# A change to a kernel

A Trainium2 kernel in raw Bass. Each change is traced through the code before it is run; then its result is given, and at the end why.

## The inputs

From the reference program:

~~~python
D_MODEL = 1024
BATCH = 1
SEQ = 256
DEPTH = 1
ATT_Q_HEADS = 8
ATT_KV_HEADS = 2
ATT_HEAD_DIM = 64
WINDOW = 128
ATT_BLOCK = 128
GLA_HEADS = 4
GLA_DK = 64
GLA_DV = 128
GLA_GATE_RANK = 16
GLA_GATE_NORMALIZER = 16.0
GLA_CHUNK = 64
N_EXPERTS = 32
TOP_K = 4
D_EXPERT = 1024
SWIGLU_LIMIT = 7.0
SWIGLU_ALPHA = 1.702
MOE_BLOCK = 128
NORM_EPS = 1e-6
ATT_WIDTH = ATT_Q_HEADS * ATT_HEAD_DIM
ATT_KV_WIDTH = ATT_KV_HEADS * ATT_HEAD_DIM
GLA_K_WIDTH = GLA_HEADS * GLA_DK
GLA_V_WIDTH = GLA_HEADS * GLA_DV
MIX_WIDTH = ATT_WIDTH + GLA_V_WIDTH
IN_SPLITS = (ATT_WIDTH, ATT_KV_WIDTH, ATT_KV_WIDTH, GLA_K_WIDTH, GLA_K_WIDTH, GLA_V_WIDTH, GLA_V_WIDTH, GLA_GATE_RANK)
IN_WIDTH = 2 * ATT_WIDTH + 2 * ATT_KV_WIDTH + 2 * GLA_K_WIDTH + 2 * GLA_V_WIDTH + GLA_GATE_RANK - ATT_WIDTH
HEAD_DIM = 64
D_MIX = D_MODEL
RG_WIDTH = 3 * D_MIX // 8
HG_WIDTH = 3 * D_MIX // 8
SC_WIDTH = D_MIX - RG_WIDTH - HG_WIDTH
RG_HEADS = RG_WIDTH // HEAD_DIM
HG_HEADS = HG_WIDTH // HEAD_DIM
def setup_inputs(seed=0):
    out = dict(first_inputs(seed))
    for name, value in second_inputs(seed + 1).items():
        if name != "x":
            out[name + "_2"] = value
    for name, value in third_inputs(seed + 2).items():
        if name != "x":
            out[name + "_3"] = value
    return out
def setup_inputs(seed=0):
    import zlib
    import numpy as np
    out = dict(_drawn_inputs(seed))
    spreads = {}
    factors = {'rg_b_r_2': 8.0, 'rg_b_i_2': 5.813}
    for name, (base, spread) in spreads.items():
        noise = np.random.default_rng([zlib.crc32(name.encode()), seed]).standard_normal(out[name].shape)
        drawn = base * np.exp(spread * noise) if base else spread * noise
        out[name] = __import__('jax').numpy.asarray(drawn.astype(out[name].dtype))
    for name, factor in factors.items():
        out[name] = (out[name] * factor).astype(out[name].dtype)
    return out
~~~

## The kernel

This version passes the check below. Parts that the changes do not touch are left out, as marked.

~~~python
from contextlib import ExitStack
import numpy as np
import concourse.bass as bass
from concourse import mybir
F32 = mybir.dt.float32
F32R = mybir.dt.float32r
I32 = mybir.dt.int32
ALU = mybir.AluOpType
ACT = mybir.ActivationFunctionType
AX = mybir.AxisListType
MUL, ADD, SUB, MAX, MIN = ALU.mult, ALU.add, ALU.subtract, ALU.max, ALU.min
T = 256
DM = 1024
KC = 8
SLOT = 2048
NSLOT = 4
NP = 3
CAP = 64
NE = 32
# ... lines 20 to 22 left out
NFF = 11
NEG = -1e30
ALPHA = 4 ** 0.25
# ... lines 26 to 31 stand in the diff
EARLY = ("tri", "swa1", "iota", "ids", "idcol", "keyrow", "keycol", "ranks", "capof", "r64", "r128", "r256", "b32", "pick2", "fold")
def const_arrays():
    f32 = np.float32
    c = {}
    c["ident"] = np.eye(128, dtype=f32)
# ... lines 37 to 101 left out
        self.sem, self.n, self.value, self.known, self.total = sem, 0, {}, None, 1
# ... lines 103 to 114 left out
class Plan:
    def __init__(self, nc, ctx, A, out):
        self.nc, self.ctx, self.A, self.out = nc, ctx, A, out
        self.counts, self.t, self.n_tiles = {}, {}, 0
        self.V, self.plist = {}, {}
        self.ps = [ctx.enter_context(nc.psum_tensor(f"bank{i}", [128, 512], F32)) for i in range(8)]
        self.loads, self.units, self.raws, self.first = [], [], {}, {}
# ... lines 122 to 128 left out
    def cc(self, name):
        tile, a, n = CONST_COLS[name]
        return self.t[tile][:, a:a + n]
# ... lines 132 to 136 left out
        self.drains, self.held, self.before, self.of = {}, {}, {}, {}
# ... lines 138 to 144 left out
    def up(self, name, *key, frees=None, by=1):
        sem = self.sem(name)
        c = self.counts[name]
        c.n += by
        if key:
            if key in c.value:
                raise ValueError(f"{name} {key} twice")
            c.value[key] = c.n
        if frees is not None:
            self.drains[frees] = (name, c.n)
        return sem, by
    def at(self, name, *key):
        sem = self.sem(name)
        if not key:
            return sem, self.counts[name].n
        known = self.counts[name].known
        return sem, (1 if known is None else known[key])
    def total(self, name):
        return self.sem(name), self.counts[name].total
    def mark(self, name, *key):
        self.sem(name)
        self.counts[name].value[key] = self.counts[name].n
    def mm(self, *key):
        return self.at("mm_done", *key)
    def act(self, *key):
        return self.at("act_done", *key)
    def dve(self, *key):
        return self.at("dve_done", *key)
    def pool(self, *key):
        return self.at("pool_done", *key)
    def MM(self, *key):
        return self.up("mm_done", *key)
    def ACT(self, *key, frees=None):
        return self.up("act_done", *key, frees=frees)
    def DVE(self, *key, frees=None):
        return self.up("dve_done", *key, frees=frees)
    def POOL(self, *key):
        return self.up("pool_done", *key)
    def bank(self, e, *key, hold=False):
        b = self.rotation.pop(0)
        if not hold:
            self.rotation.append(b)
        old, self.held[b] = self.held.get(b), key
        self.of[key] = b
        if old is not None and self.known_drain is not None:
            name, value = self.known_drain[old]
            e.wait_ge(self.sem(name), value)
        return self.ps[b]
    def release(self, *key):
        self.rotation.append(self.of[key])
    def got(self, *key):
        return self.ps[self.of[key]]
    def unit(self, name, src, a, b):
# ... lines 198 to 203 left out
    def slot(self, j):
        src, a, b, _, _ = self.loads[j]
        return self.t["ring"][0:src.shape[0], j % NSLOT, 0:a * b].rearrange("p (a b) -> p a b", a=a)
    def landed(self, j):
        return self.sem(f"landed{j % NSLOT}"), 16 * (j // NSLOT + 1)
    def raw_at(self, name):
        j = self.raws[name][1]
        return self.slot(j), self.landed(j)
    def border(self, name):
        self.raws[name] = (len(self.raws),)
    def past(self, engine, name):
        self.behind[engine] = self.raws[name][0] + 1
    def half(self, which, u):
        j, a, b, _ = self.units[u]
# ... lines 218 to 221 left out
    def lo_at(self, u):
        return self.sem("lo_done"), u + 1
    def used(self, u):
        return self.sem("unit_done"), u + 1
# ... lines 226 to 228 left out
        return 4 * p + 2 * max(0, p - 1) + c
# ... lines 230 to 236 stand in the diff
        return self.sem("expert_used"), m + 1
    def may_split(self, engine, u, upto):
        return u < min(upto, len(self.units)) and self.units[u][3] <= self.behind[engine]
def met(k, e, *name, of=("mm_done", "unit_done", "act_done", "dve_done", "pool_done")):
    for flag in of:
        e.wait_ge(*k.at(flag, "meet", *name))
def meet(k, e, own, *name):
    for flag in own:
        k.mark(flag, "meet", *name)
    met(k, e, *name)
PE_, ACT_, DVE_, POOL_ = ("mm_done", "unit_done"), ("act_done",), ("dve_done",), ("pool_done",)
def split_act(k, e, upto):
    while k.may_split("act", k.next_hi, upto):
# ... lines 250 to 252 left out
        e.wait_ge(*k.landed(j))
        if u >= NP:
            e.wait_ge(*k.used(u - NP))
# ... lines 256 to 262 left out
def loads_sp(k, e, begin, end):
    for j in range(begin, end):
        src, a, b, _, _ = k.loads[j]
        if j >= NSLOT:
            _, _, _, flag, key = k.loads[j - NSLOT]
# ... lines 268 to 297 left out
def unit_mm(k, e, bank, u, xhi, xlo, tok=(), parts=None):
    _, kk, n, _ = k.units[u]
# ... lines 300 to 327 left out
        for i, bank in enumerate(banks):
# ... lines 329 to 335 left out
def upper_act(k, e, nm, gain, bias, hi, n=KC, key="hi", frees=False):
    for c in range(n):
# ... lines 338 to 340 left out
        inc = k.ACT(nm, key, c, frees=(nm, "turn", c // 2) if frees else None)
# ... lines 342 to 347 left out
def value_dve(k, e, nm, gain, bias, c, *key):
    x, src = k.t["x"][:, c, :], k.got(nm, "turn", c // 2)[:, c % 2 * 256:(c % 2 + 1) * 256]
    inc = k.DVE(*key, frees=(nm, "turn", c // 2))
# ... lines 351 to 359 left out
            e.tensor_tensor(pair(lo, i), two(k.got(nm, "turn", i)[:, :]), pair(hi, i).bitcast(F32), SUB).then_inc(*k.DVE(nm, "lo", i, frees=(nm, "turn", i)))
# ... lines 361 to 395 left out
        e.tensor_scalar(quarter(t["unit"], b, h), quarter(t["xa"], b, h), mv[:, b, 1:2], None, MUL).then_inc(*k.DVE(nm, "unit", b, h))
# ... lines 397 to 416 left out
def chain_dve(k, e, nm, src, row, then, frees=None):
# ... lines 418 to 421 left out
        e.tensor_tensor(quarter(t["unit"], b, h), src(b, h), row[:, h * 512:(h + 1) * 512], MUL).then_inc(*k.DVE(frees=frees and frees(b, h)))
# ... lines 423 to 496 left out
    bank = k.bank(e, nm)
# ... lines 498 to 516 left out
        bank = k.bank(e, nm, c)
# ... lines 518 to 560 left out
def decay_dve(k, e, nm, q, kk, g, n, S, between=None):
# ... lines 562 to 565 left out
    for li in range(10):
        if li < 8:
            h = LEVELS[li + 1]
            nb, r, v = decay_views(k, nm, n, h)
            P, E = v(k.t[f"{nm}P{r}"]), v(k.t[f"{nm}E{(li + 1) % 2}"])
            e.wait_ge(*k.dve())
            e.tensor_tensor(E, P, P[:, :, h - 1:h].to_broadcast([128, nb, 2 * h]), SUB).then_inc(*k.DVE(nm, "E", li + 1))
        if 0 < li < 9:
            h, i = LEVELS[li], li % 2
            nb, r, v = decay_views(k, nm, n, h)
            E = v(k.t[f"{nm}E{i}"])
# ... lines 577 to 599 left out
def decay_act(k, e, nm, between=None):
    for li in range(9):
        if li < 8:
            E = k.t[f"{nm}E{(li + 1) % 2}"]
# ... lines 604 to 650 left out
def lay_params(k, g, names, early, ctx):
    rows, where = 0, []
# ... lines 653 to 656 left out
    PT = k.sb(f"PT{g}", [128, nt * 128], F32, ctx)
    PR = [k.sb(f"PR{g}_{i}", [128, 128], F32, early) for i in range(nt)]
    moves = []
    for name, n, r0 in where:
        ap = flat_param(k.A, name)
        k.V[name] = PT[:, r0:r0 + (n + 127) // 128]
        done = 0
        while done < n:
# ... lines 665 to 669 left out
            else:
                moves.append((PR[ti][pr:pr + 1, 0:n - done], ap[done:n].rearrange("(r c) -> r c", r=1)))
                done = n
    k.plist[g] = (PT, PR, moves)
# ... lines 674 to 681 left out
def params_pe(k, e, g):
    e.wait_ge(*k.total(f"params{g}"))
    for i, t in enumerate(k.plist[g][1]):
        e.transpose(k.bank(e, "params", g, i)[:, 0:128], t, k.cc("ident")).then_inc(*k.MM("params", g, i))
def params_dve(k, e, g):
    PT, PR, _ = k.plist[g]
    for i in range(len(PR)):
        e.wait_ge(*k.mm("params", g, i))
        e.tensor_copy(PT[:, i * 128:(i + 1) * 128], k.got("params", g, i)[:, 0:128]).then_inc(*k.DVE("params", g, i, frees=("params", g, i)))
    k.mark("dve_done", "params", g)
def start_act(k, e):
    A, t, n = k.A, k.t, 128
# ... lines 694 to 698 left out
    A, t, n = k.A, k.t, 128
# ... lines 700 to 730 left out
def ada_units(k, which):
    W = wview(k.A["w_ada"][0])
    for i in which:
        for h in range(2):
            k.raw(("ada", i, h), W[:, 4 * h:4 * h + 4, i * 512:(i + 1) * 512], 4, 512, "mm_done", "ada", i, h)
def ada_pe(k, e, i):
    bank = k.bank(e, "ada", i)
    for h in range(2):
        u, landed = k.raw_at(("ada", i, h))
# ... lines 740 to 743 left out
        t.then_inc(*k.MM("ada", i, h))
def flip_pe(k, e, i):
    row = k.t[f"row{i % 2}"]
    if i in ROW_TILES:
        bank = k.bank(e, "gate", i)
        e.wait_ge(*k.act("ada", i))
        e.matmul(bank[:, :], k.t["pick"], row).then_inc(*k.MM("flip", i))
        return
    e.wait_ge(*k.act("ada", i))
    for j in range(4):
        t = e.matmul(k.mod_bank[:, 4 * i + j:4 * i + j + 1], row[:, j * 128:(j + 1) * 128], k.t["pick"][:, 0:1])
    t.then_inc(*k.MM("flip", i))
def ada_act(k, e, i):
    if i >= 2:
        e.wait_ge(*k.mm("flip", i - 2))
    e.wait_ge(*k.mm("ada", i, 1))
    e.activation(k.t[f"row{i % 2}"], k.got("ada", i)[:, :], ACT.Copy).then_inc(*k.ACT("ada", i, frees=("ada", i)))
    k.past("act", ("ada", i, 1))
def gate_row_act(k, e, i):
    n, j = ROW_TILES[i]
# ... lines 764 to 785 stand in the diff
def first_pe(k, e):
    k.mod_bank = k.bank(e, "mod", hold=True)
    e.wait_ge(*k.total("ident_in"))
    e.wait_ge(*k.total("c_in"))
    e.transpose(k.bank(e, "c")[:, 0:KC], k.t["c"], k.cc("ident")[0:KC, 0:KC]).then_inc(*k.MM("c"))
    e.wait_ge(*k.dve("c"))
    for i in range(4):
        ada_pe(k, e, i)
        if i == 0:
            params_pe(k, e, 0)
# ... lines 796 to 800 left out
def first_act(k, e):
    e.wait_ge(*k.mm("c"))
    e.activation(k.t["sc"], k.got("c")[:, 0:KC], ACT.Tanh, scale=0.5).then_inc(*k.ACT("c"))
# ... lines 804 to 808 left out
def first_dve(k, e):
    t = k.t
    e.wait_ge(*k.act("c"))
    silu_dve(k, e, t["sc"], k.got("c")[:, 0:KC], t["sc"], 1.0)
    k.mark("dve_done", "c")
    k.drains[("c",)] = ("dve_done", k.counts["dve_done"].n)
    rms_dve(k, e, "pre1")
    params_dve(k, e, 0)
    e.wait_ge(*k.mm("flip", 3))
    e.tensor_tensor(t["mod"][:, 0:16], k.mod_bank[:, 0:16], k.V["b_ada"][:, 0:16], ADD).then_inc(*k.DVE())
    e.wait_ge(*k.dve())
    e.scalar_tensor_tensor(t["s1"], t["mod"][:, 8:16], 1.0, k.V["g_pre_mix"], ADD, MUL).then_inc(*k.DVE("mod", 0))
    k.past("dve", ("ada", 3, 1))
    split_dve(k, e, k.first["w_in"] + 1)
    e.wait_ge(*k.dve())
def turned_pe(k, e):
    e.wait_ge(*k.total("b1_in"))
    e.wait_ge(*k.total("small_in"))
    bank = k.bank(e, "b1T")
    for j in range(8):
        for par in range(2):
# ... lines 830 to 843 stand in the diff
def in_unit_pe(k, e, n):
    t, g = k.t, IN_ORDER[n]
    unit_mm(k, e, k.bank(e, "w_in", n), k.first["w_in"] + n, t["m_hi"], t["m_lo"], [j for j in range(2) if 2 * g + j in W_IN_TOK])
def in_unit_act(k, e, n):
# ... lines 848 to 850 left out
    e.wait_ge(*k.used(u))
    bank = k.got("w_in", n)
    inc = k.ACT("in", n, frees=None if g in (2, 7, 8) else ("w_in", n))
    if g == 3:
        e.activation(flat(t["gq"]), bank[:, :], ACT.Copy, scale=0.125).then_inc(*inc)
    elif g == 4:
        e.activation(flat(t["gk"]), bank[:, :], ACT.Copy).then_inc(*inc)
    elif g == 9:
        e.activation(t["ga"], bank[0:16, 0:256], ACT.Copy).then_inc(*inc)
    elif g in (5, 6):
        h = 2 * (g - 5)
        e.activation(t["gv"][:, :, h:h + 2, :].rearrange("p b j c -> p j b c"),
                     bank[:, :].rearrange("p (j b c) -> p j b c", j=2, b=2), ACT.Copy).then_inc(*inc)
    elif g in (7, 8):
# ... lines 865 to 878 left out
def keys_dve(k, e):
    e.wait_ge(*k.act("v"))
    bank = k.got("w_in", 5)
    for half in range(2):
        src = bank[64 - half * 64:128 - half * 64, 0:256]
        inc = k.DVE("keys", frees=("w_in", 5)) if half else k.DVE()
# ... lines 885 to 889 left out
def mixer_pe(k, e):
    t, u0 = k.t, k.first["w_in"]
    tick = Ticks(k, e, ada_next_pe)
# ... lines 893 to 896 left out
    bank = k.bank(e, "gla", "gate")
# ... lines 898 to 919 left out
    tick(1)
    in_unit_pe(k, e, 9)
    swa_values_pe(k, e, 0)
    spread_pe(k, e, "glan", t["rr"], t["pick"])
    tick(1)
    swa_turn_pe(k, e, 1)
    tick(1)
    swa_values_pe(k, e, 1)
# ... lines 928 to 934 stand in the diff
        return 64, 31, "e0", "P64"
# ... lines 936 to 951 left out
def gla_sums_dve(k, e):
# ... lines 953 to 956 left out
    e.wait_ge(*k.total("const_in"))
    e.wait_ge(*k.dve())
    for l in range(3):
        r, mid, _, P = gla_views(k, l)
# ... lines 961 to 966 left out
def gla_less_dve(k, e, l):
    r, mid, E, P = gla_views(k, l)
    v = lambda a: a.rearrange("p (n h) -> p n h", h=r)
    P, E = v(k.t["gla" + P]), v(k.t["gla" + E])
    e.wait_ge(*k.dve())
    e.tensor_tensor(E, P, P[:, :, mid:mid + 1].to_broadcast([128, 512 // r, r]), SUB).then_inc(*k.DVE("gla", "E", l))
def gla_exp_act(k, e, l):
    t = k.t
    r, mid, E, _ = gla_views(k, l)
# ... lines 976 to 984 left out
def gla_times_dve(k, e, l):
    t = k.t
    r, mid, E, _ = gla_views(k, l)
    Q, K_, E = t[f"glaqe{l % 2}"], t[f"glake{l % 2}"], t["gla" + E]
# ... lines 989 to 1001 left out
def gla_keep_dve(k, e, l):
    S = k.t["S"]
# ... lines 1004 to 1006 left out
    for c in range(2):
        e.wait_ge(*k.mm("gla", "score", l, c))
        for par in range(2):
            key = ("gla", "score", l, c, par)
            bank, h = k.got(*key), 2 * c + par
            inc = k.DVE("gla", "keep", l, c, par, frees=key)
# ... lines 1013 to 1023 left out
        bank = k.bank(e, "gla", "out", h0)
        for h in (h0, h0 + 1):
            decay_out(k, e, t["S"], h, lambda b, h=h: t["gv"][:, b, h, :], bank[:, (h - h0) * 256:(h - h0 + 1) * 256], "gla", "out", h)
def mixer_act(k, e):
    t = k.t
    tick = Ticks(k, e, ada_next_act)
# ... lines 1030 to 1059 left out
    tick(1)
# ... lines 1061 to 1065 left out
    tick(1)
    in_unit_act(k, e, 9)
    swa_parts_act(k, e, 0)
# ... lines 1069 to 1076 stand in the diff
        e.wait_ge(*k.dve("mixed", i))
# ... lines 1078 to 1084 stand in the diff
    splits_dve(k, e, 4)
    splits_dve(k, e, 5)
    e.wait_ge(*k.mm("gla", "gate"))
    for j in range(2):
        e.tensor_scalar(t["g"][:, j, :], k.got("gla", "gate")[:, j * 256:(j + 1) * 256], k.V["b_gla_gate"][:, j:j + 1], None, ADD) \
            .then_inc(*(k.DVE("gla", "z", frees=("gla", "gate")) if j else k.DVE()))
    gla_sums_dve(k, e)
    gla_times_dve(k, e, 0)
    k.past("dve", ("ada", 4, 1))
# ... lines 1094 to 1128 left out
    row_gate_dve(k, e, "g1", "g1_in", 5)
    swa_turn_dve(k, e, 2)
    swa_parts_dve(k, e, 1)
    e.wait_ge(*k.mm("flip", 9))
    e.tensor_tensor(t["mod"][:, 24:40], k.mod_bank[:, 24:40], k.V["b_ada"][:, 24:40], ADD).then_inc(*k.DVE(frees=("mod",)))
    e.wait_ge(*k.dve())
    e.scalar_tensor_tensor(t["s2"], t["mod"][:, 32:40], 1.0, k.V["g_pre_ffn"], ADD, MUL).then_inc(*k.DVE())
    for i in (2, 3):
# ... lines 1137 to 1145 stand in the diff
def row_gate_dve(k, e, n, sem, last):
    g, rows = k.t[n], k.t["scrap"]
    e.wait_ge(*k.total(sem))
    e.wait_ge(*k.act("grow", last))
    e.tensor_tensor(g, g, rows[:, 0, :], ADD).then_inc(*k.DVE())
    e.wait_ge(*k.dve())
    e.tensor_tensor(g, g, rows[:, 1, :], MUL).then_inc(*k.DVE(n, "done"))
# ... lines 1153 to 1169 left out
        g, cc = gs[a // 2], a % 2
# ... lines 1171 to 1187 left out
def swa_exp_act(k, e, x):
# ... lines 1189 to 1192 left out
    for i in range(2 * w):
        par, a = divmod(i, w)
        inc = k.ACT(frees=("swa", "s", x, par)) if a == w - 1 else k.ACT()
        e.activation(t[f"sap{x % 2}"][:, i * nk:(i + 1) * nk], k.got("swa", "s", x, par)[:, a * nk:(a + 1) * nk], ACT.Exp,
                     bias=t[f"smx{x}"][:, i:i + 1], accum_out=t[f"ssm{x}"][:, i:i + 1]).then_inc(*inc)
# ... lines 1198 to 1209 left out
    e.tensor_tensor(k.t[f"sdg{x}"], over(k.cc("ident"), w), along(k.t[f"ssm{x}"][:, 0:w], 128), MUL).then_inc(*k.POOL("swa", "d", x))
# ... lines 1211 to 1214 left out
        bank = k.bank(e, "swa", "t", x, par)
# ... lines 1216 to 1233 left out
    bank = k.bank(e, "swa", "pv", x)
# ... lines 1235 to 1246 left out
def swa_parts_act(k, e, x):
    hi, src = swa_places(k, "m_hi", x)
    e.wait_ge(*k.used(k.first["w_in"] + 9))
    e.wait_ge(*k.mm("swa", "pv", x))
    e.activation(hi, src, ACT.Copy).then_inc(*k.ACT("swa", "hi", x))
def swa_parts_dve(k, e, x):
    hi, src = swa_places(k, "m_hi", x)
    lo, _ = swa_places(k, "m_lo", x)
    e.wait_ge(*k.act("swa", "hi", x))
    e.tensor_tensor(lo, src, hi.bitcast(F32), SUB).then_inc(*k.DVE("swa", "lo", x, frees=("swa", "pv", x)))
def mixer_out_pe(k, e):
    t = k.t
    acc = acc_banks(k, e, "w_out")
# ... lines 1260 to 1269 stand in the diff
    return lambda b, h: k.used(u) if b + h == 2 else k.mm(nm, "acc", b, h)
def mixer_out_act(k, e):
# ... lines 1272 to 1285 stand in the diff
            e.wait_ge(*k.mm("pre2", "turn", c // 2))
        value_dve(k, e, "pre2", t["s2"], t["mod"][:, 24:32], c, "pre2", "out", c)
def lay_start(k):
    with ExitStack() as c:
        k.sb("expert", [128, NEXP, 2 * SLOT], F32, c)
    k.sb("ring", [128, NSLOT, SLOT])
    k.sb("hi", [128, NP, SLOT], F32R)
    k.sb("lo", [128, NP, SLOT], F32R)
# ... lines 1294 to 1319 left out
    sb("sc", 128, KC), sb("c", KC, 128), sb("mod", 128, 48)
    for n in ("s1", "s2"):
        sb(n, 128, KC)
    sb("g1", 128, DM), sb("g2", 128, DM)
# ... lines 1324 to 1334 left out
def lay_mixer(k, c):
# ... lines 1336 to 1342 left out
    sb("S", 128, 4, 3, 128), sb("og", 128, 4, 256)
# ... lines 1344 to 1350 left out
    for i in range(2):
        k.t[f"glaqe{i}"], k.t[f"glake{i}"] = og[:, i * 512:(i + 1) * 512], k.t["g2"][:, i * 512:(i + 1) * 512]
# ... lines 1353 to 1360 left out
    W = wview(k.A["w_in"][0])
# ... lines 1362 to 1370 stand in the diff
UPS = [1 if slim else 2 for slim in SLIM]
OF = [[n for n, (q, _) in enumerate(GROUPS) if q == p] for p in range(NE)]
def route_pe(k, e):
    t = k.t
    bank = k.bank(e, "logits4")
    for c in range(KC):
        if c < 4:
            e.wait_ge(*k.act("pre2", "out", c))
        else:
            e.wait_ge(*k.dve("pre2", "out", c))
        q = 32 * (c % 4)
        m = e.matmul(bank[q:q + 32, 0:256], t["wr"][:, c, :], t["x"][:, c, :], start=c < 4, stop=c >= 4, skip_group_check=True)
    m.then_inc(*k.MM("logits4"))
    bank = k.bank(e, "logits")
    e.wait_ge(*k.act("logits4"))
    for b in range(2):
# ... lines 1387 to 1392 stand in the diff
    e.matmul(bank[:, 0:NE], tri, mask[:, 0, :])
# ... lines 1394 to 1396 left out
        e.matmul(bank[:, 2 * NE:3 * NE], one, mask[:, b, :], start=b == 0, stop=b == 1)
# ... lines 1398 to 1403 stand in the diff
    e.wait_ge(*k.dve("perm"))
# ... lines 1405 to 1410 stand in the diff
    if c == 0:
        bank = k.bank(e, "gT")
        e.wait_ge(*k.dve("gates"))
        for b in range(2):
            e.transpose(bank[0:NE, b * 128:(b + 1) * 128], t["gates"][:, b, :], k.cc("ident"))
        for b in range(2):
            m = e.transpose(bank[0:NE, (2 + b) * 128:(3 + b) * 128], t["posm"][:, b, :], k.cc("ident"))
        m.then_inc(*k.MM("gT"))
    elif c == 1:
        e.wait_ge(*k.act("gT"))
        e.wait_ge(*k.dve("caps"))
        bank = k.bank(e, "perm")
# ... lines 1423 to 1428 stand in the diff
                e.matmul(k.bank(e, "b2", b, hf)[:, :], t["gT"][:, b * 128:(b + 1) * 128], t["b2"][:, hf * 512:(hf + 1) * 512]).then_inc(*k.MM("b2", b, hf))
def route_act(k, e):
    t = k.t
    e.wait_ge(*k.mm("logits4"))
    e.activation(t["parts"], k.got("logits4")[:, 0:256], ACT.Copy).then_inc(*k.ACT("logits4", frees=("logits4",)))
# ... lines 1434 to 1445 stand in the diff
            e.activation(t["acc"][:, b, hf * 512:(hf + 1) * 512], k.got("b2", b, hf)[:, :], ACT.Copy).then_inc(*k.ACT("b2", b, hf, frees=("b2", b, hf)))
def route_dve(k, e):
    t = k.t
    L, mask, gates, st = t["L"], t["mask2"][:, :, 0:NE], t["gates"], t["st"]
    e.wait_ge(*k.mm("logits"))
    e.tensor_tensor(L, k.got("logits")[:, 0:2 * NE].rearrange("p (b e) -> p b e", b=2), over(t["br"], 2), ADD).then_inc(*k.DVE(frees=("logits",)))
    e.wait_ge(*k.dve())
    for b in range(2):
# ... lines 1454 to 1457 left out
    e.tensor_tensor(gates, L, t["best"][:, :, 0:1].to_broadcast([128, 2, NE]), SUB).then_inc(*k.DVE("gates", "less"))
# ... lines 1459 to 1468 left out
    bank = k.got("places")
# ... lines 1470 to 1504 left out
    bank = k.got("perm")[:, :].rearrange("p (i e) -> p i e", i=16)
# ... lines 1506 to 1531 left out
    bank = k.bank(e, "xs", n)
# ... lines 1533 to 1545 left out
    bank = k.bank(e, "xg", n)
# ... lines 1547 to 1551 left out
    bank = k.bank(e, "G", n)
# ... lines 1553 to 1594 left out
def bias_pe(k, e, p, banks):
    t = k.t
    for n in OF[p]:
        if SLIM[n]:
            for q in range(4):
                rows = slice(q % 2 * NE, (q % 2 + 1) * NE)
# ... lines 1601 to 1603 left out
        for j in range(2):
            rows = slice(j * NE, (j + 1) * NE)
# ... lines 1606 to 1617 left out
        bank = k.got("up", n, j)
        e.tensor_scalar(t[f"sx{j}"], bank[:, 0:512:2], 7.0, None, MIN).then_inc(*k.DVE("gate", "x", n, j))
        e.tensor_scalar(a[:, j * 256:(j + 1) * 256], bank[:, 1:512:2], 7.0, -7.0, MIN, MAX).then_inc(*k.DVE(frees=("up", n, j)))
# ... lines 1621 to 1623 left out
        e.scalar_tensor_tensor(t[f"sx{j}"], t[f"sh{j}"], 1.0, t[f"sx{j}"], ADD, MUL).then_inc(*k.DVE("gate", "half", n, j))
        e.wait_ge(*k.dve())
        e.scalar_tensor_tensor(o, o, 1.0, t[f"sx{j}"], ADD, MUL).then_inc(*(k.DVE("gate", n) if j == UPS[n] - 1 else k.DVE()))
def gate_act(k, e, n):
    for j in range(UPS[n]):
        before = [m for m in range(n) if UPS[m] > j]
# ... lines 1630 to 1634 left out
    bank = k.bank(e, "aT", n)
# ... lines 1636 to 1667 left out
def scatter_pe(k, e, n):
    t = k.t
    e.wait_ge(*k.act("Y", n))
    if SLIM[n]:
        for q in range(4):
            bank, rows = k.bank(e, "back", n, q), slice(q * 32, (q + 1) * 32)
# ... lines 1674 to 1699 left out
def experts_pe(k, e):
    for p in range(NE + 1):
        if p < NE:
            ups = {n: [k.bank(e, "up", n, j, hold=True) for j in range(UPS[n])] for n in OF[p]}
        for c in range(KC):
            if p < NE:
# ... lines 1706 to 1711 stand in the diff
            elif c == 3 and p >= 2:
                for n in OF[p - 2]:
                    scatter_pe(k, e, n)
            elif c == 4 and p + 1 < NE:
# ... lines 1716 to 1719 left out
            elif c == 6 and p + 1 < NE:
# ... lines 1721 to 1734 left out
    past = over_count(k, e)
    for n in OF[NE - 1]:
        scatter_pe(k, e, n)
    for flag in PE_:
        k.mark(flag, "meet", "experts")
    return past
def experts_act(k, e):
# ... lines 1742 to 1759 left out
    past = over_count(k, e)
    met(k, e, "experts", of=PE_)
    return past
def experts_dve(k, e):
# ... lines 1764 to 1769 left out
    for p in range(NE + 1):
        if p + 1 < NE:
            for n in OF[p + 1]:
                mark_dve(k, e, n)
# ... lines 1774 to 1779 stand in the diff
    past = over_count(k, e)
    for n in OF[NE - 1]:
# ... lines 1782 to 1790 stand in the diff
            e.wait_ge(*k.dve("idx"))
        if 1 <= p < NE:
            expert[p] = e.value_load(k.t["idx"][0:1, p:p + 1], min_val=0, max_val=NE - 1)
        if p < NE:
            W = k.A["w_mlp1"][0, expert[p]].rearrange("(c p r) n -> p c (r n)", p=128, r=2)
            for c in range(4):
# ... lines 1797 to 1802 stand in the diff
            for i in range(2):
# ... lines 1804 to 1809 stand in the diff
    return e.value_load(k.t["count"][0:1, 0:1], min_val=0, max_val=T)
def overflow_sp(k, e):
# ... lines 1812 to 1814 left out
    e.wait_ge(*k.expert_free(NE * 6 - 1))
    with e.If(e.value_load(t["count"][0:1, 0:1], min_val=0, max_val=T) >= 1):
        for x in range(NE):
            W1, W2 = wview(k.A["w_mlp1"][0, x]), wview(k.A["w_mlp2"][0, x])
            for h in range(4):
                if x or h:
                    e.wait_ge(*(k.at("slow_mm_done", x, "up", h - 1) if h else k.at("slow_mm_done", x - 1, "down", 1)))
                e.dma_start(wt, W1[:, :, h * 512:(h + 1) * 512]).then_inc(*k.up("slow_in", x, "up", h, by=16))
            for hf in range(2):
                e.wait_ge(*(k.at("slow_mm_done", x, "down", 0) if hf else k.at("slow_mm_done", x, "up", 3)))
                e.dma_start(wt, W2[:, :, hf * 512:(hf + 1) * 512]).then_inc(*k.up("slow_in", x, "down", hf, by=16))
        e.wait_ge(*k.at("slow_mm_done", NE - 1, "down", 1))
# ... lines 1827 to 1867 left out
def overflow_dve(k, e, past):
    t, b1T = k.t, k.t["b1T"]
    with e.If(past >= 1):
# ... lines 1871 to 1877 left out
        for x in range(NE):
            for h in range(4):
                for j in range(2):
# ... lines 1881 to 1884 left out
                    e.wait_ge(*k.at("slow_dve_done"))
                    e.tensor_tensor(t["s_x"], bank[:, 0:256], b1T[:, c:c + 1, x].to_broadcast([128, 256]), ADD).then_inc(*k.up("slow_dve_done"))
                    e.tensor_tensor(out, bank[:, 256:512], b1T[:, c + 1:c + 2, x].to_broadcast([128, 256]), ADD).then_inc(*k.up("slow_dve_done"))
                    e.wait_ge(*k.at("slow_dve_done"))
                    e.tensor_scalar(t["s_x"], t["s_x"], 7.0, None, MIN).then_inc(*k.up("slow_dve_done", x, h, j, "x"))
                    e.tensor_scalar(out, out, 7.0, -7.0, MIN, MAX).then_inc(*k.up("slow_dve_done"))
                    e.wait_ge(*k.at("slow_act_done", x, h, j))
                    e.wait_ge(*k.at("slow_dve_done"))
                    e.scalar_tensor_tensor(t["s_x"], t["s_th"], 1.0, t["s_x"], ADD, MUL).then_inc(*k.up("slow_dve_done"))
                    e.wait_ge(*k.at("slow_dve_done"))
                    e.scalar_tensor_tensor(out, out, 1.0, t["s_x"], ADD, MUL).then_inc(*k.up("slow_dve_done", x, h, j))
            for hf in range(2):
                for b in range(2):
                    av = t["acc"][:, b, hf * 512:(hf + 1) * 512]
                    e.wait_ge(*k.at("slow_mm_done", x, "down", hf, b))
                    e.scalar_tensor_tensor(av, k.ps[2 + b][:, :], t["gov"][:, b, x:x + 1], av, MUL, ADD).then_inc(*k.up("slow_dve_done", x, "down", hf, b))
        e.wait_ge(*k.at("slow_dve_done", NE - 1, "down", 1, 1))
    met(k, e, "experts", of=PE_)
    k.past("dve", "overflow")
    e.wait_ge(*k.dve())
def moe_out_act(k, e):
    acc = k.t["acc"]
# ... lines 1907 to 1912 stand in the diff
    k.last_dense, k.last_load = len(k.units) - 1, len(k.loads)
    k.border("overflow")
    k.wide = k.t["expert"][:, NSLOT // 2, :].rearrange("p (k n) -> p k n", k=KC)
    with ExitStack() as ci:
        bi = lambda name, *sh: k.sb(name, sh, F32, ci)
        bi("htok", 128, 2, DM)
# ... lines 1919 to 1956 left out
def normed_dve(k, e, nm, chunks):
    y, gain = k.t["y2"], k.V["mix_out_gain_2"]
# ... lines 1959 to 1982 left out
        bank = k.bank(e, "hg", "out", c)
# ... lines 1984 to 2017 left out
    for n, bd, _, _ in RG:
# ... lines 2019 to 2189 left out
        for n, bd, o, _ in RG:
# ... lines 2191 to 2209 left out
        e.tensor_tensor(y[:, 6:8, :], y[:, 6:8, :], z[:, 18:20, :], MUL).then_inc(*k.DVE("sc", "y"))
# ... lines 2211 to 2256 left out
def conv_ffn_act(k, e):
# ... lines 2258 to 2260 left out
    done = sums_done(k, "ple_proj", 0)
# ... lines 2262 to 2290 left out
    done = sums_done(k, "ple_gate")
# ... lines 2292 to 2298 left out
def conv_ffn_dve(k, e):
# ... lines 2300 to 2324 left out
    done = sums_done(k, "cf", k.cf_down[NFF - 1] - k.first["cf"])
# ... lines 2326 to 2331 left out
    xa, unit = t["xa"], t["unit"]
# ... lines 2333 to 2356 left out
    A = k.A
# ... lines 2358 to 2393 left out
def norm_act(k, e, nm, ln):
    t, mv = k.t, k.t["moments"]
    gain, bias = k.V[ln + "_g_3"], k.V[ln + "_b_3"]
# ... lines 2397 to 2426 left out
def norm_dve(k, e, nm, ln, u, scale):
    t, mv = k.t, k.t["moments"]
    gain, bias = k.V[ln + "_g_3"], k.V[ln + "_b_3"]
# ... lines 2430 to 2440 left out
        e.tensor_scalar(t["unit"][:, 1, cols], t["xa"][:, 1, cols], mv[:, 1, 0:1], mv[:, 1, 1:2], SUB, MUL).then_inc(*k.DVE(nm, "unit", 1, h))
# ... lines 2442 to 2451 left out
        e.scalar_tensor_tensor(t["unit"][:, b, :], t["xa"][:, b, :], mv[:, b, 0:1], t["rows"][:, 0, :], SUB, MUL).then_inc(*k.DVE())
# ... lines 2453 to 2456 left out
        e.scalar_tensor_tensor(t["unit"][:, b, :], t["unit"][:, b, :], mv[:, b, 1:2], t["rows"][:, 1, :], MUL, ADD).then_inc(*k.DVE("out", b))
# ... lines 2458 to 2481 left out
    e.tensor_scalar(t["rows"], t["rows"], ALPHA, None, MUL).then_inc(*k.POOL())
# ... lines 2483 to 2543 left out
    e.tensor_scalar(t["rows"][:, 0, :], t["rows"][:, 0, :], ALPHA, None, MUL).then_inc(*k.POOL())
# ... lines 2545 to 2572 left out
        bank = k.bank(e, "gm", "mix", i)
# ... lines 2574 to 2626 left out
        e.activation(v, v, ACT.Identity, bias=mv[:, 0, 2:3], scale=mv[:, 0, 1:2]).then_inc(*k.ACT("gm", "unit", i))
# ... lines 2628 to 2674 left out
        o, u, bank = t[f"tmp{i % 2}"], t[f"gel{i % 4}"], k.got("gm", "mix", i)
# ... lines 2676 to 2765 left out
        bank = k.got("nsa", g)
        if g in k.ropes:
            rope_act(k, e, g)
        elif g in (7, 9):
# ... lines 2770 to 2794 left out
        elif g in k.ropes:
# ... lines 2796 to 2830 left out
        bank = k.bank(e, "cmp", nm, h)
# ... lines 2832 to 2845 left out
    t, bank = k.t, k.bank(e, "cmp", "k", "out")
# ... lines 2847 to 2865 left out
    t, bank = k.t, k.bank(e, "cmp", "v", "out")
# ... lines 2867 to 2872 left out
    bank = k.got("cmp", "v", "out")[0:60, 0:256].rearrange("p (g d) -> p g d", g=4)
# ... lines 2874 to 2886 left out
def short_dve(k, e, n, step):
# ... lines 2888 to 2901 left out
    gate = t["gt"][:, n, :].rearrange("p (h b) -> p h b", b=3)[:, :, 0]
# ... lines 2903 to 2915 left out
    bank = k.bank(e, "short", "turn", n)
# ... lines 2917 to 2923 left out
def job_scores_pe(k, e, x):
# ... lines 2925 to 2927 left out
    for cc in range(2):
# ... lines 2929 to 2933 left out
    for par in range(2):
        late = banks[par][:, :].rearrange("p (a k) -> p a k", k=nk)[:, :, n * 128:nk]
# ... lines 2936 to 2943 left out
def job_exp_act(k, e, x):
# ... lines 2945 to 2948 left out
    for par in range(2):
        e.wait_ge(*k.dve("att", "max", x, par))
        for a in range(w):
            i = par * w + a
            e.activation(t[f"ap{x % 3}"][:, i * nk:(i + 1) * nk], k.got("att", "s", x, par)[:, a * nk:(a + 1) * nk], ACT.Exp,
                         bias=t[f"amx{x % 4}"][:, i:i + 1], accum_out=t[f"asm{x % 4}"][:, i:i + 1]) \
# ... lines 2955 to 2978 left out
        bank = k.bank(e, "att", "t", x, par)
# ... lines 2980 to 2998 left out
        bank = k.bank(e, "att", "o", n, g, hold=True)
        e.wait_ge(*k.act("short", "turn", n))
        e.wait_ge(*k.dve("cmp", "v"))
        for cc in range(2):
            e.matmul(bank[:, cc * 128:(cc + 1) * 128], t["vcm"][:, g, 2 * cc:2 * cc + 2, :].rearrange("p a d -> p (a d)"), t[f"spT{n}"][:, g * 128:(g + 1) * 128],
                     start=cc == 0, stop=False, skip_group_check=True)
    bank = k.got("att", "o", n, g)
# ... lines 3006 to 3008 left out
        src, b, cc = (0, i % 2, i // 2) if n else (i // 2, 0, i % 2)
# ... lines 3010 to 3088 left out
    A = k.A
    k.sb("rows", [128, 2, DM], F32, ctx), k.sb("stats", [128, 2, 2, 6], F32, ctx)
# ... lines 3091 to 3105 left out
    A = k.A
# ... lines 3107 to 3127 left out
    A = k.A
# ... lines 3129 to 3196 left out
def program_dve(k, e):
# ... lines 3198 to 3215 left out
    nsa_dve(k, e)
    ffn3_dve(k, e, "l1_ffn2")
# ... lines 3218 to 3224 stand in the diff
        meet(k, e, POOL_, n)
    first_residual_pool(k, e)
    gmlp_pool(k, e)
    meet(k, e, POOL_, "gm")
# ... lines 3229 to 3231 left out
    meet(k, e, POOL_, "nsa_in")
    nsa_pool(k, e)
    residual_pool(k, e, "l1_ffn2", "nsa", "l1_ln2")
# ... lines 3235 to 3241 stand in the diff
    out_sp(k, e)
def program(nc, A, out):
    ctx = ExitStack()
    with ctx:
# ... lines 3246 to 3261 left out
        def _(eng):
            program_pe(k, eng)
        @block.scalar
        def _(eng):
            program_act(k, eng)
        @block.vector
        def _(eng):
            program_dve(k, eng)
        @block.gpsimd
        def _(eng):
            program_pool(k, eng)
        @block.sync
        def _(eng):
            program_sp(k, eng)
def declare(nc, inputs):
    arrays, A = {}, {}
# ... lines 3278 to 3280 left out
        A[name] = nc.dram_tensor("in_" + name, a.shape, mybir.dt.from_np(a.dtype), kind="ExternalInput").ap()
# ... lines 3282 to 3291 left out
~~~

## The check

Each version is built for the chip and then run in the instruction-level simulator with its race detector on. The run must end, and the outputs must be finite and agree with the reference within bounds. A version can fail by a data race, a semaphore race, a deadlock, NaN or inf, wrong values, a read of memory that it has not written, or a refusal by the build. The simulator fills memory that was never written with NaN and refuses most reads of bytes that still belong to an earlier tile. The race detector takes semaphore waits and drains, with what follows from them, as order. Queue order serves between TensorE's matmuls and transposes, except in the row-tile case below; on another engine it does not order a compute instruction's write after an earlier compute instruction's read, whatever the distance. It also counts as data races, when nothing orders them, two engines on one PSUM bank and 32-partition quadrant, reads included; two matmuls from different row tiles of one tiling mode into one bank and quadrant; and two Pool instructions in which different Q7 cores both read or both write the same 16 partitions, the cores being counted from each operand's start partition. A wait on an engine's compute instruction covers its earlier compute instructions. Most reads of SBUF or PSUM bytes last written under another tensor's name are refused, padding included.

## Change 1, to the kernel above

~~~diff
--- before.py
+++ after.py
@@ -26,6 +26,7 @@
 LEVELS = (0, 1, 2, 4, 8, 16, 32, 64, 128)
 EPS = 1e-6
 NEXP = 5
+SLOTS = (3, 2, 4, 1, 0)
 BY_RANK = [*WIDE, *(p for p in range(1, NE) if p not in WIDE + THIN), *THIN, 0]
 RANKS = [BY_RANK.index(p) for p in range(NE)]
 CAPS = [2 * CAP if p in WIDE else THIN_CAP if p in THIN else CAP for p in range(NE)]
@@ -230,7 +231,7 @@
     def down_load(self, p, i):
         return (self.up_load(p + 1, 4) if p < NE - 1 else 6 * NE - 2) + i
     def expert_slot(self, m):
-        return self.t["expert"][:, m % NEXP, :]
+        return self.t["expert"][:, SLOTS[m % NEXP], :]
     def expert_landed(self, m):
         return self.sem(f"expert_in{m % NEXP}"), 16 * (m // NEXP + 1)
     def expert_free(self, m):
@@ -764,22 +765,55 @@
     e.wait_ge(*k.mm("flip", i))
     e.activation(k.t[n][:, j * 512:(j + 1) * 512], k.got("gate", i)[:, :], ACT.Copy).then_inc(*k.ACT("grow", i, frees=("gate", i)))
 ROW_TILES = {4: ("g1", 0), 5: ("g1", 1), 10: ("g2", 0), 11: ("g2", 1)}
+LATE = (10, 11)
+def late_row(k, i):
+    n, j = ROW_TILES[i]
+    return k.t[n][:, j * 512:(j + 1) * 512]
+def late_ada_pe(k, e, i, h):
+    if h == 0:
+        k.bank(e, "ada", i, hold=True)
+    u, landed = k.raw_at(("ada", i, h))
+    e.wait_ge(*landed)
+    for q in range(4):
+        c = 4 * h + q
+        t = e.matmul(k.got("ada", i)[32 * q:32 * q + 32, :], k.t["sc"][:, c:c + 1].to_broadcast([128, 32]), u[:, q, :], start=h == 0, stop=h == 1, skip_group_check=True)
+    t.then_inc(*k.MM("ada", i, h))
+    if h == 1:
+        k.release("ada", i)
+def late_row_act(k, e, i):
+    e.wait_ge(*k.mm("ada", i, 1))
+    e.activation(late_row(k, i), k.got("ada", i)[:, :], ACT.Copy).then_inc(*k.ACT("ada", i, frees=("ada", i)))
+    k.past("act", ("ada", i, 1))
+def late_flip_pe(k, e, i):
+    bank = k.bank(e, "gate", i)
+    e.wait_ge(*k.act("ada", i))
+    e.matmul(bank[:, :], k.t["pick"], late_row(k, i)).then_inc(*k.MM("flip", i))
+def late_gate_pool(k, e):
+    g, bias, gain = k.t["g2"], k.t["unit"][:, 1, :], k.t["g1"]
+    e.wait_ge(*k.mm("pre2", "turn", 3))
+    for out, row in ((bias, k.A["b_ada"][0][5 * DM:6 * DM]), (gain, k.A["g_post_ffn"][0])):
+        e.dma_start(out, row.partition_broadcast(128)).then_inc(*k.up("g2_in", by=16))
+    e.wait_ge(*k.total("g2_in"))
+    e.wait_ge(*k.act("grow", LATE[-1]))
+    e.tensor_tensor(g, g, bias, ADD).then_inc(*k.POOL())
+    e.wait_ge(*k.pool())
+    e.tensor_tensor(g, g, gain, MUL).then_inc(*k.POOL("g2", "done"))
 class Ticks:
     def __init__(self, k, e, step):
         self.k, self.e, self.step, self.next = k, e, step, 4
     def __call__(self, n):
-        for _ in range(min(n, 13 - self.next)):
+        for _ in range(min(n, LATE[0] + 1 - self.next)):
             self.step(self.k, self.e, self.next)
             self.next += 1
 def ada_next_pe(k, e, i):
     if i == 4:
         e.wait_ge(*k.dve("mod", 0))
-    if i < 12:
+    if i < LATE[0]:
         ada_pe(k, e, i)
     if i > 4:
         flip_pe(k, e, i - 1)
 def ada_next_act(k, e, i):
-    if i < 12:
+    if i < LATE[0]:
         ada_act(k, e, i)
     if i - 1 in ROW_TILES:
         gate_row_act(k, e, i - 1)
@@ -830,14 +864,20 @@
             a = (2 * j + par) * NE
             t = e.transpose(bank[:, a:a + NE], k.t["b1"][0:NE, j * 256 + par:(j + 1) * 256:2], k.cc("ident")[0:NE, 0:NE])
     t.then_inc(*k.MM("b1T"))
+    bank = k.bank(e, "late params")
     for g in (1, 2):
-        params_pe(k, e, g)
+        e.wait_ge(*k.total(f"params{g}"))
+        for i, rows in enumerate(k.plist[g][1]):
+            t = e.transpose(bank[:, (2 * g - 2 + i) * 128:(2 * g - 1 + i) * 128], rows, k.cc("ident"))
+    t.then_inc(*k.MM("late params"))
 def turned_dve(k, e):
     e.wait_ge(*k.total("small_in"))
     e.wait_ge(*k.mm("b1T"))
     e.tensor_copy(flat(k.t["b1T"]), k.got("b1T")[:, :]).then_inc(*k.DVE(frees=("b1T",)))
+    e.wait_ge(*k.mm("late params"))
     for g in (1, 2):
-        params_dve(k, e, g)
+        inc = k.DVE("params", g, frees=("late params",) if g == 2 else None)
+        e.tensor_copy(k.plist[g][0], k.got("late params")[:, (g - 1) * 256:g * 256]).then_inc(*inc)
 IN_ORDER = (3, 4, 9, 0, 1, 2, 5, 6, 7, 8)
 W_IN_TOK = (5, 10, 11, 12, 13)
 OUT_ORDER = (0, 2, 3, 1)
@@ -928,7 +968,6 @@
     swa_turn_pe(k, e, 2)
     tick(1)
     swa_values_pe(k, e, 2)
-    tick(2)
     k.release("mod")
 def gla_views(k, l):
     if l == 0:
@@ -1069,8 +1108,6 @@
     tick(1)
     swa_turn_act(k, e, 1)
     tick(1)
-    e.wait_ge(*k.dve("g1", "done"))
-    gate_rows_act(k, e, "g2_in", 5 * DM, "g_post_ffn")
     swa_parts_act(k, e, 1)
     swa_turn_act(k, e, 2)
     for i in (2, 3):
@@ -1078,7 +1115,6 @@
         e.activation(pair(t["m_hi"], i), pair(t["o"], i), ACT.Copy).then_inc(*k.ACT("mixed", "hi", i))
     tick(1)
     swa_parts_act(k, e, 2)
-    tick(2)
 def mixer_dve(k, e):
     t = k.t
     lower_dve(k, e, "pre1", t["s1"], t["mod"][:, 0:8], t["m_hi"], t["m_lo"])
@@ -1137,9 +1173,8 @@
         e.wait_ge(*k.act("mixed", "hi", i))
         e.tensor_tensor(pair(t["m_lo"], i), pair(t["o"], i), pair(t["m_hi"], i).bitcast(F32), SUB).then_inc(*k.DVE("mixed", "lo", i))
     swa_parts_dve(k, e, 2)
-    k.past("dve", ("ada", 11, 1))
+    k.past("dve", ("ada", 9, 1))
     split_dve(k, e, k.first["w_out"] + 2)
-    row_gate_dve(k, e, "g2", "g2_in", 11)
 def gate_rows_act(k, e, sem, at, gain):
     for i, row in enumerate((k.A["b_ada"][0][at:at + DM], k.A[gain][0])):
         e.dma_start(k.t["scrap"][:, i, :], row.partition_broadcast(128)).then_inc(*k.up(sem, by=16))
@@ -1260,10 +1295,11 @@
     for n, i in enumerate(OUT_ORDER):
         e.wait_ge(*(k.dve("swa", "lo", i + 1) if i < 2 else k.dve("mixed", "lo", i)))
         rows_pe(k, e, "w_out", acc, k.first["w_out"] + n, pair(t["m_hi"], i), pair(t["m_lo"], i), n == 0, n == 3)
-        if n == 1:
-            turned_pe(k, e)
     acc_free(k, "w_out")
-    meet(k, e, PE_, "post1")
+    for flag in PE_:
+        k.mark(flag, "meet", "post1")
+    late_ada_pe(k, e, 10, 0)
+    met(k, e, "post1")
     turn_rows_pe(k, e, "pre2", done=k.dve)
 def sums_done(k, nm, last=3):
     u = k.first[nm] + last
@@ -1272,14 +1308,13 @@
     t = k.t
     for g in range(4):
         split_act(k, e, k.first["w_out"] + g + 3)
-    e.wait_ge(*k.dve("g2", "done"))
+    e.wait_ge(*k.dve("g1", "done"))
     chain_act(k, e, "post1", lambda b, h: k.got("w_out", "acc", b, h)[:, :], sums_done(k, "w_out"), "pre2")
     upper_act(k, e, "pre2", t["s2"], t["mod"][:, 24:32], t["x"], 4, "out", True)
 def mixer_out_dve(k, e):
     t = k.t
     for g in range(4):
         split_dve(k, e, k.first["w_out"] + g + 3)
-    turned_dve(k, e)
     chain_dve(k, e, "post1", lambda b, h: k.got("w_out", "acc", b, h)[:, :], t["g1"], "pre2", lambda b, h: ("w_out", "acc", b, h))
     for c in range(4, KC):
         if c % 2 == 0:
@@ -1362,9 +1397,10 @@
     for n, g in enumerate(IN_ORDER):
         k.unit("w_in", W[:, :, g * 256:min(2320, (g + 1) * 256)], KC, min(256, 2320 - g * 256))
         if n >= 6:
-            ada_units(k, range(n - 2, n - 1) if n < 9 else range(7, 12))
+            ada_units(k, range(n - 2, n - 1) if n < 9 else range(7, LATE[0]))
     for i in OUT_ORDER:
         k.unit("w_out", wview(k.A["w_out"][0])[:, 2 * i:2 * i + 2, :], 2, DM)
+    ada_units(k, LATE)
 GROUPS = [(p, s) for p in range(NE) for s in range(2 if p in WIDE else 1)]
 SLIM = [p in THIN for p, _ in GROUPS]
 COLS = [256 if slim else 512 for slim in SLIM]
@@ -1387,6 +1423,7 @@
         m = e.matmul(bank[:, b * NE:(b + 1) * NE], t["parts"][:, b * 128:(b + 1) * 128], k.cc("fold"))
     m.then_inc(*k.MM("logits"))
     to_tok_pe(k, e, "htok", t["x"])
+    late_ada_pe(k, e, 10, 1)
     bank, tri, one = k.bank(e, "places"), k.cc("tri"), t["one1"]
     mask = t["mask2"][:, :, 0:NE]
     e.wait_ge(*k.dve("mask"))
@@ -1398,6 +1435,7 @@
     for b in range(2):
         m = e.matmul(bank[0:2 * NE, 3 * NE:3 * NE + 1], t["mask2"][:, b, :], one[:, 0:1], start=b == 0, stop=b == 1)
     m.then_inc(*k.MM("places"))
+    late_ada_pe(k, e, 11, 0)
     e.wait_ge(*k.act("htok", 1, 1))
     for n in OF[0]:
         select_x_pe(k, e, n)
@@ -1405,6 +1443,7 @@
     e.matmul(k.bank(e, "idx")[0:1, 0:NE], k.cc("idcol")[0:NE, :], t["perm"][0:NE, :]).then_inc(*k.MM("idx"))
     for n in OF[0]:
         turn_x_pe(k, e, n)
+    late_ada_pe(k, e, 11, 1)
 def route_rest_pe(k, e, c):
     t, one = k.t, k.t["one1"]
     perm = t["perm"][0:NE, :]
@@ -1423,6 +1462,9 @@
         for i in range(4):
             e.matmul(bank[:, i * NE:(i + 1) * NE], t["gT"][:, i * 128:(i + 1) * 128], perm)
         e.matmul(bank[:, 4 * NE:5 * NE], one[0:NE, :], t["caps"]).then_inc(*k.MM("perm"))
+    elif c == 2:
+        for i in LATE:
+            late_flip_pe(k, e, i)
     elif c == 3:
         for b in range(2):
             for hf in range(2):
@@ -1434,12 +1476,16 @@
     to_tok_act(k, e, "htok", t["htok"])
     e.wait_ge(*k.dve("gates", "less"))
     e.activation(t["gates"], t["gates"], ACT.Exp).then_inc(*k.ACT("gates"))
+    late_row_act(k, e, 10)
     for n in OF[0]:
         select_x_act(k, e, n)
     for n in OF[0]:
         turn_x_act(k, e, n)
+    late_row_act(k, e, 11)
     e.wait_ge(*k.mm("gT"))
     e.activation(t["gT"], k.got("gT")[0:NE, :], ACT.Copy).then_inc(*k.ACT("gT", frees=("gT",)))
+    for i in LATE:
+        gate_row_act(k, e, i)
     for b in range(2):
         for hf in range(2):
             e.wait_ge(*k.mm("b2", b, hf))
@@ -1706,6 +1752,8 @@
                 up_pe(k, e, p, c, ups)
             if p == 0:
                 route_rest_pe(k, e, c)
+            if p == 4 and c == 5:
+                turned_pe(k, e)
             if c == 1 and p >= 1:
                 for n in OF[p - 1]:
                     turn_a_pe(k, e, n)
@@ -1774,6 +1822,8 @@
         if p >= 2:
             for n in OF[p - 2]:
                 scatter_dve(k, e, n)
+        if p == 4:
+            turned_dve(k, e)
         if p < NE:
             for n in OF[p]:
                 gate_dve(k, e, n)
@@ -1782,9 +1832,16 @@
         scatter_dve(k, e, n, "acc")
     k.mark("dve_done", "meet", "experts")
     return past
+def dense_left(k, e, s):
+    if s < NSLOT // 2:
+        for j in range(k.last_load - NSLOT, k.last_load):
+            if j % NSLOT // 2 == s:
+                _, _, _, flag, key = k.loads[j]
+                e.wait_ge(*(k.lo_at(key) if flag == "lo_done" else k.at(flag, *key)))
+        return
+    halves = [(2 * s - NSLOT + i) % NP for i in range(2)]
+    e.wait_ge(*k.used(max(u for u in range(k.last_dense + 1) if u % NP in halves)))
 def experts_sp(k, e):
-    e.wait_ge(*k.lo_at(k.last_dense))
-    e.wait_ge(*k.used(k.last_dense))
     expert = [0] * NE
     for p in range(NE + 1):
         if p == 1:
@@ -1797,6 +1854,8 @@
                 m = k.up_load(p, c)
                 if m >= NEXP:
                     e.wait_ge(*k.expert_free(m - NEXP))
+                else:
+                    dense_left(k, e, SLOTS[m])
                 e.dma_start(k.expert_slot(m), W[:, c, :]).then_inc(k.sem(f"expert_in{m % NEXP}"), 16)
         if p >= 1:
             W = k.A["w_mlp2"][0, expert[p - 1]].rearrange("(i p r) n -> p i (r n)", p=128, r=4)
@@ -1804,6 +1863,8 @@
                 m = k.down_load(p - 1, i)
                 if m >= NEXP:
                     e.wait_ge(*k.expert_free(m - NEXP))
+                else:
+                    dense_left(k, e, SLOTS[m])
                 e.dma_start(k.expert_slot(m), W[:, i, :]).then_inc(k.sem(f"expert_in{m % NEXP}"), 16)
 def over_count(k, e):
     e.wait_ge(*k.dve("count"))
@@ -1907,6 +1968,7 @@
     chain_act(k, e, "post2", lambda b, h: quarter(acc, b, h), lambda b, h: k.dve("acc", b, h), "mix2")
 def moe_out_dve(k, e):
     acc = k.t["acc"]
+    e.wait_ge(*k.pool("g2", "done"))
     chain_dve(k, e, "post2", lambda b, h: quarter(acc, b, h), k.t["g2"], "mix2")
 def lay_moe(k, c):
     k.sb("acc", [128, 2, DM], F32, c)
@@ -3218,7 +3280,9 @@
     last_norm_dve(k, e, "l1_ffn2", last["l1_ffn2"], 0.5)
 def program_pool(k, e):
     start_pool(k, e)
-    for n in ("post1", "experts", "post2"):
+    meet(k, e, POOL_, "post1")
+    late_gate_pool(k, e)
+    for n in ("experts", "post2"):
         meet(k, e, POOL_, n)
     decay_pool(k, e, "hg", k.t["hS"])
     for n in ("mix2", "fin2"):
@@ -3235,7 +3299,7 @@
 def program_sp(k, e):
     loads_sp(k, e, 0, k.last_load)
     experts_sp(k, e)
-    e.wait_ge(*k.expert_free(max(m for m in range(6 * NE) if 2 * (m % NEXP) < NSLOT)))
+    e.wait_ge(*k.expert_free(max(m for m in range(6 * NE) if 2 * SLOTS[m % NEXP] < NSLOT)))
     loads_sp(k, e, k.last_load, k.last_load + NSLOT)
     overflow_sp(k, e)
     loads_sp(k, e, k.last_load + NSLOT, len(k.loads))
~~~

### Trace

1. The diff in order.
- `SLOTS = (3, 2, 4, 1, 0)`; `expert_slot` maps m % 5 through it (SBUF `expert`).
- New `late_*` functions: ada tiles 10 and 11, held PSUM banks, `g2`, `unit[:, 1, :]`, `g1`, semaphore `g2_in` on Pool. Ticks stop at 10.
- `turned_pe`/`turned_dve`: four parameter transposes share one bank, "late params".
- Mixer: `tick(2)` removed on PE and ACT; the g2 rows go from ACT and DVE; `past("ada", 9, 1)`.
- `mixer_out_*`: `turned_pe` and `turned_dve` removed, `late_ada_pe(10, 0)` added, ACT waits on g1 instead of g2.
- Load list: ada 10, 11 after w_out.
- Route: late ada halves, row copies, flips.
- Experts: `turned_*` at p == 4; `dense_left` replaces two SP waits.
- `moe_out_dve` waits for Pool; `program_pool` and the SP free wait change.

2. Expert slots. `expert` is 5 × 4096 words; ring is 8192 words (physical slots 0, 1), hi 6144, lo 6144. Slot 2 = hi0, hi1; slot 3 = hi2, lo0; slot 4 = lo1, lo2. `(2 * s - NSLOT + i) % NP` gives {0,1}, {2,0}, {1,2}, which match. The printed lists give 10 w_in and 4 w_out units, so with units 0..13 slot 3 waits on unit 12 and the others on 13. m = 3 takes slot 1, m = 4 slot 0.

3. Do the ring slots close? The last four loads are ada (10,0), (10,1), (11,0), (11,1), all flagged `mm_done`. `j % NSLOT // 2 == s` picks two for each slot. PE issues `late_ada_pe(k, e, 11, 1)` at the end of `route_pe`, before the first `up_pe`, so SP waiting for it cannot form a cycle. Earlier contents of each ring slot were waited out by `loads_sp`. Closed. At the end, SLOTS below 2 means m % 5 in {3, 4}; the greatest m up to 191 is 189, and `expert_free` counts m + 1. Closed. `overflow_sp` waits for 191, so `k.wide` in slot 2 is free.

4. Late ada arithmetic. h = 0 uses c = 0..3 with `start`, h = 1 uses c = 4..7 and accumulates. Output rows 32q..32q+31 are a different quadrant for each q, and the Trainium skill's PSUM page says `first_mm` clears only the bank and quadrants written. K is 128, so there are no row tiles. The bank stays held between halves, with `release` only after h = 1, so no other group clears it. Closed.

5. Is g2 ordered? ACT copies into the g2 half after `mm("ada", i, 1)`; the earlier PE reads of `glake` in g2 precede that matmul on PE. The flip waits `act("ada", i)`, and `gate_row_act` waits `mm("flip", i)` before overwriting. Pool waits `act("grow", 11)`, which covers 10. `moe_out_dve` waits `pool("g2","done")`. Closed.

6. Pool writes `unit[:, 1, :]` and `g1` by DMA after `mm("pre2","turn",3)`, the last transpose of `unit`. The g1 read in `chain_dve` post1 feeds `unit` and so precedes that transpose. `e.wait_ge(*k.total("g2_in"))` covers both DMAs. Does `chain_act` of post2 write `unit`? Its body is left out. Its wait before post1 moves from g2 to g1 done; the g1 reader uses `scrap`, which suggests that `scrap` is its scratch. Nothing printed makes this a fault.

7. Ticks. 4..10 is seven steps, where 4..12 was nine, and two were removed at the end. Step 10 does flip 9, which DVE awaits. `past("dve", ("ada", 9, 1))` gives 20, the raw count in front of w_out. Closed as far as printed.

8. ACT and PE order in route: PE issues 10,1, then places, 11,0, xs, idx, xg, 11,1, gT, perm, flips, b2. ACT does row 10, xs, xg, row 11, gT, the gate rows, b2. Each ACT wait is met by PE work that does not need a later ACT step. No cycle in these printed lines.

9. The moved turned block. Its transposes at p == 4, c == 5 take two banks; DVE serves them before `gate_dve` of p = 4, and its work just before them is `scatter_dve` of p - 2, whose PE side is at c == 3. Some allocations between are left out. The widths need two PR tiles per group; `lay_params` sizes are left out. PR lives in `early`. Several EARLY constants (`tri`, `idcol`, `fold`) are still read in route, which is consistent with `early` reaching that far.

10. The waits that leave with the removed calls. Before, PE ran `turned_pe` inside w_out at n == 1, with
`e.wait_ge(*k.total("b1_in"))`
`e.wait_ge(*k.total("small_in"))`
and DVE ran `turned_dve` before the post1 chain, with `e.wait_ge(*k.total("small_in"))`. Did the block itself need them? The b1T transposes read `b1` and `ident`; the DVE copy of b1T reads only PSUM. The `small_in` wait in `turned_dve` protects nothing in that function, so it served later DVE reads.

11. Which reads come between the old place and the new one? `route_pe` starts with `e.matmul(bank[q:q + 32, 0:256], t["wr"][:, c, :], t["x"][:, c, :], ...)` behind only `act("pre2","out",c)` or the DVE twin. `route_dve` waits `mm("logits")` and then reads `over(t["br"], 2)`. At p = 0, c = 3 PE reads `t["b2"]` behind no printed wait on its DMA. `bias_pe` reads bias rows from p = 0 on. All run before p == 4, c == 5. The diff adds no `small_in` or `b1_in` wait in front of them.

12. Could another path order them? `meet("post1")` exchanges compute counters only, so it would carry the DMA only if some engine had already waited for it. Of the DMA counts `late_gate_pool` waits just for `g2_in`. The expert loads have their own semaphores. Program order after the issuing engine's DMA start is no help: the Trainium skill's DMA page says that only the full completion increment shows that the data has landed. The DMA lines in `start_act` and its neighbour are left out, so which tensor sits on `small_in` is inferred from the wait's otherwise idle place in `turned_dve`. A second wait in a left-out body would save it; none is printed.

13. Effect: the DMAs start long before, so the values would normally be present and neither NaN nor wrong numbers would be expected. The detector, however, sees a DMA write to `wr`, `br`, `b1` or `b2` and an engine read that no wait joins, whatever the timing.

14. Weighing. Slot remapping, ring release, held banks and g2 all close. The unresolved items (PR count, rotation at p == 4) have no printed contradiction. The strongest fault is the loss of the small-parameter waits ahead of routing, met first at the `wr` matmul or the `br` add. Forecast: a data race between the parameter DMAs and the first routing reads, with the reservation that a left-out line may hold another wait.

Verdict before the run: it fails with a data race (chance of passing: 36 in 100).

### Result

The version failed with a data race.

~~~text
RaceCondition: Single-core race (core 0)
READ(wr_31) without proper synchronization with prior op WRITE(wr_31) that updates small_in to 64, but this READ only waited on small_in >= 0. The prior op is SDMA packets on SWDGE queue 0 (qPoolDynamic) engines 0,1,2,3,4,5,6,7,8,9,10,11,12,13,14,15 (#37 on engine 0).
Prior Instruction I-32160 :  PL DMACopy wait:S[mm_done]>=67 out=[dt.float32@wr_31_set:[[256, 128], [32, 8], [1, 32]]] in=[dt.float32@in_w_router_set:[[32, 128], [4096, 8], [1, 32]]] queue=qPoolDynamic mode=Copy oob_is_err=True cce_op=AluOpType.bypass single_packet=False ant_dge_precooked=False  update:S[small_in]+=16
Current Instruction I-1076 :  PE Matmult wait:S[act_done]>=94 out=[dt.float32@bank2_set:[[512, 32], [1, 256]]] in=[dt.float32@x_8_set:[[2048, 128], [1, 256]], dt.float32@wr_31_set:[[256, 128], [1, 32]]] start_tensor_calc=True stop_tensor_calc=False tile_size=(128, 32) tile_position=(0, 0) 
~~~

## Trying a fix

Step 11 found this fault: PE's `wr` matmul, waiting only `act_done` 94, saw `small_in >= 0`, while Pool's DMA raises it to 64. Both totals must be awaited before the last w_out products, so that `post1` carries them onward; DVE regains its own wait.

~~~diff
--- before.py
+++ after.py
@@ -1296,4 +1296,7 @@
         e.wait_ge(*(k.dve("swa", "lo", i + 1) if i < 2 else k.dve("mixed", "lo", i)))
         rows_pe(k, e, "w_out", acc, k.first["w_out"] + n, pair(t["m_hi"], i), pair(t["m_lo"], i), n == 0, n == 3)
+        if n == 1:
+            e.wait_ge(*k.total("b1_in"))
+            e.wait_ge(*k.total("small_in"))
     acc_free(k, "w_out")
     for flag in PE_:
@@ -1316,4 +1319,5 @@
     for g in range(4):
         split_dve(k, e, k.first["w_out"] + g + 3)
+    e.wait_ge(*k.total("small_in"))
     chain_dve(k, e, "post1", lambda b, h: k.got("w_out", "acc", b, h)[:, :], t["g1"], "pre2", lambda b, h: ("w_out", "acc", b, h))
     for c in range(4, KC):
~~~

PE waits where `turned_pe` used to wait, before the products that `post1` counts, so reads of `wr`, `br`, `b2` and the bias rows follow their DMAs. No semaphore count or space changes, and waits that held at these places before should not deadlock. The moved transposes at p == 4 stay a risk: left-out lines may reuse the early parameter tiles, or the late g2 work may hide a second race. A pass is more likely than not. Chance of passing: 77 in 100.

The patched version passed the check.

The run confirms that the patch cures the race; the patched version was not run on a chip. The cause's "must be awaited before the last w_out products" is false: waits at the head of `route_pe` would also precede the read. The added DVE wait is not needed for `br` either: DVE reads it after `mm("logits")`, which PE raises after its own waits. That `b2` and the bias rows needed these waits is a guess at left-out lines; no hunk ran alone.

## Why change 1 failed

The rule is the one that step 12 takes from the Trainium skill's DMA page: only the full completion increment shows that the data has landed. Before the change, PE took both waits at n == 1 of w_out, and `meet(k, e, PE_, "post1")` passed that order on, since later w_out products raise the counters that the meeting awaits. The waits moved with the block and so left routing uncovered.

On a chip the hazard is real, since nothing makes PE wait for the DMA. The DMA waits only for `mm_done>=67`; how long before the routing read its data lands is not printed, and this was not run on a chip.

The trace in hindsight. Steps 10 and 11 decided it. Step 10's "so it served later DVE reads" does not follow: PE took its waits before the b1T transposes, so `mm("b1T")` already ordered DVE after those DMAs. Step 13 lists `b1` among the exposed tensors: its read in `turned_pe` keeps its waits, but `bias_pe` reads bias rows from p = 0 on, before them. Step 12 inferred from left-out lines that `wr` sits on `small_in`; the message settles that, and that no hidden wait on PE covers it. That `br` is on the same semaphore is likely; the message names only `wr_31`. The doubts of step 9 (PR count, bank rotation) and of step 6 (`unit`, `scrap`) are closed for the simulator by the patched version, which keeps those lines.

To carry over. When a block that begins with DMA waits is moved later, list every tensor that its semaphores cover and find the first reader on each engine between the old place and the new one; each needs the DMA's completion ordered before it, here by a wait on the full count, its own or one carried over by another engine's signal.
